# A change to a kernel

A Trainium2 kernel in Tile. Each change is traced through the code before it is run; then its result is given, and at the end why.

## The inputs

From the reference program:

~~~python
D_MODEL = 1024
BATCH = 1
SEQ = 1024
DEPTH = 2
DEC_BATCH = 1
DEC_SEQ = 64
PAST_LEN = 512
CHUNK = 64
N_MIXERS = 2
N_ATTN_LAYERS = (DEPTH + 1) // 2
N_SSM_LAYERS = DEPTH // 2
N_HEADS = 16
N_KV_HEADS = 4
HEAD_DIM = D_MODEL // N_HEADS
Q_PER_KV = N_HEADS // N_KV_HEADS
QKV_DIM = (N_HEADS + 2 * N_KV_HEADS) * HEAD_DIM
ROT_DIM = HEAD_DIM // 4
ROPE_THETA = 500000.0
WINDOW = 128
BAND_CHUNKS = WINDOW // CHUNK
GROUP_SIZE = 16
N_GROUPS = D_MODEL // GROUP_SIZE
STATE_DIM = 64
D_FF = 2816
CONV_WIDTH = 3
NORM_EPS = 1e-6
NEG_INF = -1e30
kernel_name = 'swa_sink_s5_convffn_stream_step'
_drawn_inputs = setup_inputs
def setup_inputs(seed: int = 0) -> dict:
    key = jax.random.key(seed)
    ks = iter(jax.random.split(key, 40))
    f32 = jnp.float32
    def nrm(shape, scale=1.0):
        return jax.random.normal(next(ks), shape, f32) * scale
    na, ns = N_ATTN_LAYERS, N_SSM_LAYERS
    win_rows = min(WINDOW, PAST_LEN)
    lam_im = jnp.pi * jnp.arange(STATE_DIM, dtype=f32)[None, None, :] + nrm((ns, N_GROUPS, STATE_DIM), 0.01)
    return {
        'x_prompt': nrm((BATCH, SEQ, D_MODEL)),
        'x_sample': nrm((DEC_BATCH, DEC_SEQ, D_MODEL)),
        'cache_k': nrm((na, DEC_BATCH, win_rows, N_KV_HEADS, HEAD_DIM)),
        'cache_v': nrm((na, DEC_BATCH, win_rows, N_KV_HEADS, HEAD_DIM)),
        'state_ssm_re': nrm((ns, DEC_BATCH, N_GROUPS, STATE_DIM), 0.5),
        'state_ssm_im': nrm((ns, DEC_BATCH, N_GROUPS, STATE_DIM), 0.5),
        'cache_conv': nrm((DEPTH, DEC_BATCH, CONV_WIDTH - 1, 2 * D_FF)),
        'g_pre_mix': 1.0 + nrm((DEPTH, D_MODEL), 0.05),
        'g_post_mix': 1.0 + nrm((DEPTH, D_MODEL), 0.05),
        'g_pre_ffn': 1.0 + nrm((DEPTH, D_MODEL), 0.05),
        'g_post_ffn': 1.0 + nrm((DEPTH, D_MODEL), 0.05),
        'w_qkv': nrm((na, D_MODEL, QKV_DIM), D_MODEL ** -0.5),
        'b_qkv': nrm((na, QKV_DIM), 0.02),
        'attn_sinks': nrm((na, N_HEADS), 0.5),
        'w_o': nrm((na, D_MODEL, D_MODEL), D_MODEL ** -0.5),
        'b_o': nrm((na, D_MODEL), 0.02),
        'ssm_lam_re': -0.5 + nrm((ns, N_GROUPS, STATE_DIM), 0.01),
        'ssm_lam_im': lam_im,
        'ssm_log_dt': jax.random.uniform(next(ks), (ns, N_GROUPS), f32, math.log(1e-3), math.log(1e-1)),
        'ssm_b_re': nrm((ns, N_GROUPS, STATE_DIM, GROUP_SIZE), (2 * GROUP_SIZE) ** -0.5),
        'ssm_b_im': nrm((ns, N_GROUPS, STATE_DIM, GROUP_SIZE), (2 * GROUP_SIZE) ** -0.5),
        'ssm_c_re': nrm((ns, N_GROUPS, GROUP_SIZE, STATE_DIM), (2 * STATE_DIM) ** -0.5),
        'ssm_c_im': nrm((ns, N_GROUPS, GROUP_SIZE, STATE_DIM), (2 * STATE_DIM) ** -0.5),
        'ssm_d': nrm((ns, D_MODEL)),
        'w_glu': nrm((ns, D_MODEL, 2 * D_MODEL), D_MODEL ** -0.5),
        'b_glu': nrm((ns, 2 * D_MODEL), 0.02),
        'w_up': nrm((DEPTH, D_MODEL, 2 * D_FF), D_MODEL ** -0.5),
        'conv_w': nrm((DEPTH, CONV_WIDTH, 2 * D_FF), CONV_WIDTH ** -0.5),
        'conv_b': nrm((DEPTH, 2 * D_FF), 0.02),
        'w_down': nrm((DEPTH, D_FF, D_MODEL), D_FF ** -0.5),
    }
def setup_inputs(seed=0):
    import zlib
    import numpy as np
    out = dict(_drawn_inputs(seed))
    spreads = {}
    factors = {'attn_sinks': 8.0, 'ssm_lam_re': 15.91, 'b_glu': 3.101}
    for name, (base, spread) in spreads.items():
        noise = np.random.default_rng([zlib.crc32(name.encode()), seed]).standard_normal(out[name].shape)
        drawn = base * np.exp(spread * noise) if base else spread * noise
        out[name] = jnp.asarray(drawn.astype(out[name].dtype))
    for name, factor in factors.items():
        out[name] = (out[name] * factor).astype(out[name].dtype)
    return out
~~~

## The kernel

This version passes the check below. Parts that the changes do not touch are left out, as marked.

~~~python
import math
from contextlib import ExitStack, contextmanager
import concourse.bass as bass
import concourse.tile as tile
from concourse import mybir
from concourse._compat import with_exitstack
F32 = mybir.dt.float32
F32R = mybir.dt.float32r
I32 = mybir.dt.int32
AF = mybir.ActivationFunctionType
ALU = mybir.AluOpType
AX = mybir.AxisListType
P = 128
D = 1024
KD = 8
SEQ, DEC, PAST = 1024, 64, 512
T = SEQ + DEC
BLK = [(0, 384), (384, 384), (768, 320)]
DFF = 2816
KF = DFF // P
MAGIC = 0x5F3759DF
AHEAD = 2
LOW = 1500
HIGH = 500
NC_ = 137
OBC, OCC, OTB = 128, 320, 576
PRM = 852
class Core:
    def __init__(self, ctx, tc, a):
        self.ctx, self.tc, self.nc, self.a = ctx, tc, tc.nc, a
        nc = self.nc
        pool = lambda n, **k: ctx.enter_context(tc.tile_pool(name=n, bufs=1, **k))
        self.ready, self.wsrc = [], [("w_qk", 8), ("w_qk", 9), ("w_v", 0), ("w_v", 1)] + [("w_qk", m) for m in range(KD)]
        self.wsrc += [("w_o", m) for m in range(KD)]
        for i in range(2):
            for c in range(KF // 2 + 1):
                if c < KF // 2:
                    self.wsrc += [("w_up", i, m + e) for m in (2 * c, 2 * c + 1) for e in (0, KF)]
                if c > 0:
                    self.wsrc += [("w_down", i, 2 * c - 2 + e) for e in range(2)]
            if i == 0:
                self.wsrc += [("w_glu", m + e) for m in range(KD) for e in (0, KD)]
        self.const = pool("const")
        self.wts = pool("wts")
        self.blk = pool("blk")
        self.yp = pool("yp")
        self.tmp = pool("tmp")
        self.small = pool("small")
        self.ps = pool("ps", space=bass.MemoryType.PSUM)
        self.dram = pool("dr", space=bass.MemoryType.DRAM)
        jp = self.col_minus_row()
        self.ident = self.const.tile([P, P], F32, name="ident")
        nc.vector.tensor_scalar(self.ident, jp, 0.0, None, op0=ALU.is_equal)
        self.ones = self.const.tile([P, 1], F32, name="ones")
        nc.vector.memset(self.ones, 1.0 / D)
        pp = a["pp"]
        self.pp = self.const.tile([P, pp.shape[1]], F32, name="ppt")
        nc.gpsimd.dma_start(self.pp, pp)
        self.nsnk = self.const.tile([P, 8], F32, name="nsnk")
        nc.vector.tensor_scalar(self.nsnk, self.pp[:, PPO["snk"]:PPO["snk"] + 8], -1.0, None, op0=ALU.mult)
    def col_minus_row(self):
        jp = self.t4([P, P], "jp", I32)
        self.nc.gpsimd.iota(jp, pattern=[[1, P]], base=0, channel_multiplier=-1)
        return jp
    def bt(self, pool, b, name, dt=F32):
        n = BLK[b][1]
        if b < 2:
            return pool.tile([P, KD, n], dt, name=name, tag=pool.name + "A", bufs=4 if pool is self.blk else 2)
        return pool.tile([P, KD, n], dt, name=name, tag=pool.name + "B", bufs=2 if pool is self.blk else 1)
    def t4(self, shape, name, dt=F32):
        return self.tmp.tile(shape, dt, name=name, tag="t4", bufs=5)
    def big(self, shape, name, dt=F32R):
        return self.wts.tile(shape, dt, name=name, tag="big", bufs=6)
    @contextmanager
    def later(self, n):
        p = self.tc.cur_priority
        self.tc.cur_priority = p + n
        yield
        self.tc.cur_priority = p
    @contextmanager
    def boundary(self):
        with self.tc.tile_pool(name="bd", bufs=1) as self.bd:
            yield
    def n2(self, n, name):
        return self.bd.tile([P, 2, n], F32, name=name, bufs=2)
    def pt(self, shape, name):
        return self.prep.tile(shape, F32, name=name, tag="pt", bufs=2)
    def mm_ps(self, name="mm"):
        return self.ps.tile([P, 512], F32, name=name, tag="mm", bufs=5)
    def sm_ps(self, name="sm"):
        return self.ps.tile([P, 512], F32, name=name, tag="sm", bufs=2)
    @staticmethod
    def staged(units, lag=1):
        live = []
        for u in units + [None] * 8:
            if u is not None:
                live.append(u)
            for v in list(reversed(live)):
                if next(v, StopIteration) is StopIteration:
                    live.remove(v)
    @staticmethod
    def tail_order(n, k):
        return [(m, b) for m in range(n - k) for b in range(3)] + [(m, b) for b in range(3) for m in range(n - k, n)]
    def unit(self, src):
        while len(self.wsrc) and len(self.ready) < 1 + AHEAD:
            x = self.wsrc.pop(0)
            self.ready.append((x, self.load_unit(x)))
        x, w = self.ready.pop(0)
        assert x is src or x == src, "order of use"
        return w
    def load_unit(self, src):
        nc = self.nc
        ap = self.a[src[0]]
        for i in src[1:]:
            ap = ap[i]
        raw = self.wts.tile([P, D], F32, name="raw", bufs=2)
        nc.sync.dma_start(raw, ap)
        w = self.big([P, 2, D], "whl")
        nc.scalar.activation(w[:, 0], raw, AF.Copy)
        nc.vector.tensor_sub(w[:, 1], raw, w[:, 0].bitcast(F32))
        return w
    def mm3(self, out, w, sl, xh, xl, start, stop):
        nc = self.nc
        nc.tensor.matmul(out, w[:, 0, sl], xl, start=start, stop=False)
        nc.tensor.matmul(out, w[:, 0, sl], xh, start=False, stop=False)
        nc.tensor.matmul(out, w[:, 1, sl], xh, start=False, stop=stop)
    def rstd(self, src, n, tag, extra=False, bcast=True):
        nc = self.nc
        acc = self.n2(n, tag)
        nc.scalar.activation(acc, src[:, 0:2], AF.Square)
        for q in range(1, 4):
            sq = self.n2(n, tag)
            nc.scalar.activation(sq, src[:, 2 * q:2 * q + 2], AF.Square)
            nc.vector.tensor_add(acc, acc, sq)
        p0 = self.tc.cur_priority
        self.tc.cur_priority = p0 - HIGH
        cuts = [(c, min(c + P, n)) for c in range(0, n, P)] + ([(n - P, n)] if extra else [])
        pr = self.ps.tile([P, 512], F32, name="pr", tag="sp", bufs=1) if tag == "sqa" else self.sm_ps("pr")
        st = pr[:, 384:]
        for i, (c, e) in enumerate(cuts):
            for h in range(2):
                nc.tensor.matmul(st[:e - c, i:i + 1], acc[:, h, c:e], self.ones, start=h == 0, stop=h == 1)
        nt = len(cuts)
        v = self.small.tile([P, 4, 4], F32, name="nv", bufs=2)
        x, hx, r, t = (v[:, i, :nt] for i in range(4))
        if n % P:
            nc.vector.memset(v, 1.0)
            k = n // P
            nc.vector.tensor_scalar(x[:, :k], st[:, :k], 1e-6, None, op0=ALU.add)
            nc.vector.tensor_scalar(x[:n % P, k:k + 1], st[:n % P, k:k + 1], 1e-6, None, op0=ALU.add)
            if extra:
                nc.vector.tensor_scalar(x[:, k + 1:], st[:, k + 1:nt], 1e-6, None, op0=ALU.add)
        else:
            nc.vector.tensor_scalar(x, st[:, :nt], 1e-6, None, op0=ALU.add)
        ri = r.bitcast(I32)
        nc.vector.tensor_scalar(ri, x.bitcast(I32), 1, None, op0=ALU.logical_shift_right)
        nc.vector.tensor_scalar(hx, x, -0.5, None, op0=ALU.mult)
        nc.vector.tensor_scalar(ri, ri, -1.0, float(MAGIC), op0=ALU.mult, op1=ALU.add)
        for _ in range(3):
            nc.vector.tensor_mul(t, r, r)
            nc.vector.tensor_mul(t, t, hx)
            nc.vector.scalar_tensor_tensor(r, t, 1.5, r, op0=ALU.add, op1=ALU.mult)
        for i, (c, e) in enumerate(cuts[:(n + P - 1) // P] if bcast else []):
            w = e - c
            nc.tensor.transpose(pr[:, c:e], r[:w, i:i + 1].to_broadcast([w, P]), self.ident[:w, :w])
        self.tc.cur_priority = p0
        return pr, r
    def pre_norm(self, xt, b, g, rb, extra=False):
        nc = self.nc
        t0, n = BLK[b]
        hh, hl = self.bt(self.blk, b, "hh", F32R), self.bt(self.blk, b, "hl", F32R)
        for k in range(KD):
            gk = g[:, k:k + 1]
            nc.scalar.activation(hh[:, k], xt[:, k], AF.Copy, scale=gk)
            nc.vector.scalar_tensor_tensor(hl[:, k], xt[:, k], gk, hh[:, k].bitcast(F32), op0=ALU.mult, op1=ALU.subtract)
        pr, r = self.rstd(xt, n, "sqb", extra)
        nc.scalar.activation(rb[:, t0:t0 + n], pr[:, :n], AF.Copy)
        return hh, hl, r
    def post_norm(self, y, b, g, xsrc):
        nc = self.nc
        n = BLK[b][1]
        pr, _ = self.rstd(y, n, "sqa")
        for q in range(4):
            xl = self.n2(n, "xl")
            nc.sync.dma_start(xl, xsrc[:, 2 * q:2 * q + 2])
            for k in range(2 * q, 2 * q + 2):
                nc.vector.scalar_tensor_tensor(y[:, k], y[:, k], g[:, k:k + 1], pr[:, :n], op0=ALU.mult, op1=ALU.mult)
            (nc.gpsimd if q % 2 or b < 2 else nc.vector).tensor_add(y[:, 2 * q:2 * q + 2], y[:, 2 * q:2 * q + 2], xl)
    def ffn(self, i, h, rb, after, side=None):
        nc, tc, a = self.nc, self.tc, self.a
        off = PPO
        cw = lambda j, m: self.pp[:, off["cw"] + (i * 3 + j) * 44 + m:off["cw"] + (i * 3 + j) * 44 + m + 1]
        cb = lambda m: self.pp[:, off["cb"] + i * 44 + m:off["cb"] + i * 44 + m + 1]
        y = [None] * 3
        cst = self.small.tile([P, 44, 2, 2], F32, name="cst", bufs=1)
        def up_start(m):
            w = self.unit(("w_up", i, m))
            u = self.t4([P, T + 4], "u")
            nc.vector.memset(u[:, 0:2], 0.0)
            c0 = off["cc"] + (i * 44 + m) * 2
            nc.vector.tensor_copy(u[:, SEQ + 2:SEQ + 4], self.pp[:, c0:c0 + 2])
            return w, u
        def up_block(w, u, b):
            t0, n = BLK[b]
            ps = self.mm_ps()
            for k in range(KD):
                self.mm3(ps[:, :n], w, slice(k * P, (k + 1) * P), h[b][0][:, k], h[b][1][:, k], k == 0, k == KD - 1)
            np_ = min(n, SEQ - t0)
            nc.vector.tensor_mul(u[:, t0 + 2:t0 + 2 + np_], rb[:, t0:t0 + np_], ps[:, :np_])
            if np_ < n:
                nc.vector.tensor_mul(u[:, SEQ + 4:], rb[:, SEQ:], ps[:, np_:n])
        def up_tile(m):
            if m in first:
                w, u = first.pop(m)
            else:
                w, u = up_start(m)
                for b in range(3):
                    up_block(w, u, b)
            nc.vector.tensor_copy(cst[:, m], bass.AP(tensor=u.tensor, offset=u[:, SEQ:SEQ + 2].offset,
                                                     ap=[u.ap[0], [T + 2 - SEQ, 2], [1, 2]]))
            t = self.t4([P, T + 2], "t")
            nc.scalar.activation(t, u[:, 0:T + 2], AF.Identity, bias=cb(m), scale=cw(0, m))
            nc.vector.scalar_tensor_tensor(t, u[:, 1:T + 3], cw(1, m), t, op0=ALU.mult, op1=ALU.add)
            nc.vector.scalar_tensor_tensor(t, u[:, 2:T + 4], cw(2, m), t, op0=ALU.mult, op1=ALU.add)
            return t
        def g_tile(f):
            ta = up_tile(f)
            nc.scalar.activation(ta, ta, AF.Gelu_apprx_tanh)
            tb = up_tile(KF + f)
            nc.vector.tensor_mul(ta[:, :SEQ], ta[:, :SEQ], tb[:, :SEQ])
            nc.vector.tensor_mul(ta[:, SEQ + 2:], ta[:, SEQ + 2:], tb[:, SEQ + 2:])
            gp = self.big([P, 2, T], "g")
            for s, d, n in ((0, 0, SEQ), (SEQ + 2, SEQ, DEC)):
                nc.scalar.activation(gp[:, 0, d:d + n], ta[:, s:s + n], AF.Copy)
                nc.vector.tensor_sub(gp[:, 1, d:d + n], ta[:, s:s + n], gp[:, 0, d:d + n].bitcast(F32))
            return gp
        def down(c, gs, last):
            ws = [self.unit(("w_down", i, 2 * c + k)) for k in range(2)]
            def part(b):
                t0, n = BLK[b]
                if c == 0:
                    y[b] = self.bt(self.yp, b, "y")
                for m in range(KD):
                    ps = self.mm_ps()
                    for k in range(2):
                        self.mm3(ps[:, :n], ws[k], slice(m * P, (m + 1) * P), gs[k][:, 0, t0:t0 + n], gs[k][:, 1, t0:t0 + n],
                                 k == 0, k == 1)
                    if c == 0:
                        nc.scalar.activation(y[b][:, m], ps[:, :n], AF.Copy)
                    else:
                        nc.vector.tensor_add(y[b][:, m], y[b][:, m], ps[:, :n])
                if last:
                    after(b, y[b])
            for b in range(3):
                part(b)
        first = {m: up_start(m) for m in (0, KF, 1)}
        for b in range(3):
            for w, u in first.values():
                up_block(w, u, b)
        prev = None
        for c in range(KF // 2):
            gs = []
            f_ = 2 * c
            for k in range(2):
                gs.append(g_tile(2 * c + k))
                for _ in range(1 if f_ + k < 3 else 2):
                    if side is not None:
                        with self.later(LOW):
                            next(side, None)
            if prev is not None:
                down(c - 1, prev, False)
            prev = gs
        nc.gpsimd.dma_start(a["o_conv"][i], cst.rearrange("p m s j -> p (m s j)"))
        if side is not None:
            for _ in side:
                pass
            self.hd = []
            self.pms = [self.ssm_pm(q) for q in range(6)]
        with self.boundary():
            down(KF // 2 - 1, prev, True)
    def attention(self, h, rb, after):
        nc, tc, a = self.nc, self.tc, self.a
        off = PPO
        with tc.tile_pool(name="at", bufs=1) as ap:
            kT = ap.tile([P, 2, T + P], F32, name="kT")
            vt = ap.tile([P, 10, 2 * P], F32, name="vt")
            cs = self.big([P, 2, T], "cs", F32)
            bv = self.t4([P, 2 * P], "bv")
            nc.gpsimd.dma_start(cs, a["rope"])
            nc.gpsimd.dma_start(bv, a["b_v"].to_broadcast([P, 2 * P]))
            nc.gpsimd.dma_start(kT[:, :, T:], a["cache_k"])
            nc.gpsimd.dma_start(vt[:, 9], a["cache_v"])
            swap = [i + 8 if i < 8 else i - 8 if i < 16 else i for i in range(32)]
            q = [None] * 3
            def rope_tile(m, dst):
                w = self.unit(("w_qk", m))
                for b, (t0, n) in enumerate(BLK):
                    ps = self.mm_ps()
                    for k in range(KD):
                        self.mm3(ps[:, :n], w, slice(k * P, (k + 1) * P), h[b][0][:, k], h[b][1][:, k], k == 0, k == KD - 1)
                    x = self.t4([P, 2, n], "rx")
                    bc = off["bqkv"] + m
                    nc.vector.tensor_mul(x[:, 0], rb[:, t0:t0 + n], ps[:, :n])
                    nc.scalar.activation(x[:, 0], x[:, 0], AF.Identity, bias=self.pp[:, bc:bc + 1])
                    nc.vector.stream_shuffle(x[:, 1], x[:, 0], swap)
                    nc.gpsimd.tensor_mul(x[:, 1], x[:, 1], cs[:, 1, t0:t0 + n])
                    nc.vector.tensor_mul(x[:, 0], x[:, 0], cs[:, 0, t0:t0 + n])
                    nc.vector.tensor_add(dst(b), x[:, 0], x[:, 1])
            for p in range(2):
                rope_tile(8 + p, lambda b: kT[:, p, BLK[b][0]:BLK[b][0] + BLK[b][1]])
            wv = [self.unit(("w_v", i)) for i in range(2)]
            for tt in range(9):
                b = min(tt // 3, 2)
                o = tt * P - BLK[b][0] if tt < 8 else BLK[2][1] - P
                ps = self.mm_ps()
                for k in range(KD):
                    w, s = wv[k // 4], slice((k % 4) * 256, (k % 4) * 256 + 256)
                    hh, hl = h[b][0][:, k, o:o + P], h[b][1][:, k, o:o + P]
                    nc.tensor.matmul(ps[:, :256], hl, w[:, 0, s], start=k == 0, stop=False)
                    nc.tensor.matmul(ps[:, :256], hh, w[:, 0, s], start=False, stop=False)
                    nc.tensor.matmul(ps[:, :256], hh, w[:, 1, s], start=False, stop=k == KD - 1)
                i = tt - 3 * b if tt < 8 else 3
                nc.vector.scalar_tensor_tensor(vt[:, tt], ps[:, :256], h[b][2][:, i:i + 1], bv, op0=ALU.mult, op1=ALU.add)
            for p in range(2):
                nc.gpsimd.dma_start(a["o_kp"][:, p], kT[:, p, SEQ - P:SEQ])
                nc.gpsimd.dma_start(a["o_ks"][:, p, :64], kT[:, p, T + 64:])
                nc.gpsimd.dma_start(a["o_ks"][:, p, 64:], kT[:, p, SEQ:T])
            nc.gpsimd.dma_start(a["o_vp"], vt[:, 7])
            nc.gpsimd.dma_start(a["o_vs"][:64], vt[64:, 9])
            nc.gpsimd.dma_start(a["o_vs"][64:], vt[64:, 8])
            for b in range(3):
                q[b] = self.bt(self.yp, b, "q")
            for m in range(8):
                rope_tile(m, lambda b: q[b][:, m])
            oh = [None] * 3
            def scores(c, p):
                b = min(c // 6, 2)
                t0 = c * 64 - BLK[b][0]
                odd = c == 16 or c % 2 == 1
                nk = 64 * min(c + 1, 3) if c < 16 else 192
                k0 = max(c - 2, 0) * 64 if c < 16 else SEQ
                if c == 16:
                    tiles = [8, 9]
                elif odd:
                    tiles = [(c - 3) // 2, (c - 1) // 2]
                else:
                    tiles = [(c - 2) // 2, c // 2]
                first = 1 if c < 2 else 0
                qb = self.t4([P, 4, 2, 64], "qb")
                nc.gpsimd.memset(qb[:64, :, 1], 0.0)
                nc.gpsimd.memset(qb[64:, :, 0], 0.0)
                nc.vector.tensor_copy(qb[:64, :, 0], q[b][:64, p * 4:p * 4 + 4, t0:t0 + 64])
                nc.vector.tensor_copy(qb[64:, :, 1], q[b][64:, p * 4:p * 4 + 4, t0:t0 + 64])
                bg = self.big([P, 2, D], "ptT", F32)
                pt = bg[:, 0].rearrange("q (j e k) -> q j e k", j=4, e=4)
                tT = bg[:, 1].rearrange("k (i c) -> k i c", i=2)
                if odd:
                    if c != 1:
                        nc.gpsimd.memset(pt[:, :, 0], 0.0)
                    e0 = 4 - nk // 64
                else:
                    nc.gpsimd.memset(pt[:, :, 3], 0.0)
                    e0 = 3 - nk // 64
                s4 = self.small.tile([P, 5, 4], F32, name="s4", bufs=3)
                mx, nm, sm, es, rr = (s4[:, i] for i in range(5))
                sps = []
                for jj in range(2):
                    ps = self.mm_ps("sps")[:, :2 * nk].rearrange("q (j k) -> q j k", j=2)
                    for j in range(2):
                        nc.tensor.matmul(ps[:, j], qb[:, 2 * jj + j].rearrange("d a q -> d (a q)"), kT[:, p, k0:k0 + nk],
                                         start=True, stop=True)
                    nc.vector.tensor_reduce(mx[:, 2 * jj:2 * jj + 2], ps, axis=AX.X, op=ALU.max)
                    sps.append(ps)
                snk = self.pp[:, off["snk"] + p * 4:off["snk"] + p * 4 + 4]
                nc.vector.scalar_tensor_tensor(nm, mx, -0.125, self.nsnk[:, p * 4:p * 4 + 4], op0=ALU.mult, op1=ALU.min)
                nc.vector.tensor_add(es, snk, nm)
                for j in range(4):
                    nc.scalar.activation(pt[:, j, e0:e0 + nk // 64].rearrange("q e k -> q (e k)"), sps[j // 2][:, j % 2], AF.Exp,
                                         bias=nm[:, j:j + 1], scale=0.125, accum_out=sm[:, j:j + 1])
                nc.scalar.activation(es, es, AF.Exp)
                yield
                nc.vector.tensor_add(sm, sm, es)
                nc.vector.reciprocal(rr, sm)
                pv = pt[:, :, e0:e0 + nk // 64].rearrange("q j e k -> q j (e k)")
                nc.vector.tensor_mul(pv, pv, rr[:, :, None].to_broadcast([P, 4, nk]))
                for i in range(first, 2):
                    ps = self.mm_ps("tps")
                    for j in range(4):
                        nc.tensor.transpose(ps[:, j * P:(j + 1) * P], pt[:, j, 2 * i:2 * i + 2].rearrange("q e k -> q (e k)"),
                                            self.ident)
                    if i == 0:
# ... lines 392 to 396 left out
                for e in range(2):
                    for i in range(first, 2):
                        nc.tensor.matmul(po[64 * e:64 * e + 64, :256],
                                         vt[:, tiles[i], (2 * p + e) * 64:(2 * p + e) * 64 + 64],
                                         tT[:, i].rearrange("k (j a q) -> k a j q", j=4, a=2)[:, e], start=i == first, stop=i == 1)
# ... lines 402 to 424 left out
    def ssm_setup(self):
        nc, a = self.nc, self.a
        NG = 64
        self.prm = self.dram.tile([P, NG, PRM], F32, name="prm")
        self.kd = self.dram.tile([NG * 32, 15, 16], F32, name="kd")
        self.sd = self.dram.tile([P, NG, 2, 16], F32, name="sd")
        self.cf = self.const.tile([P, 5, NG], F32, name="cf")
        self.sg = self.const.tile([P, 2], F32, name="sg")
        nc.vector.memset(self.sg[:64, 0:1], -1.0)
        nc.vector.memset(self.sg[64:, 0:1], 1.0)
        nc.vector.memset(self.sg[:64, 1:2], 1.0)
        nc.vector.memset(self.sg[64:, 1:2], -1.0)
    def ssm_small(self):
        nc, a = self.nc, self.a
        V = nc.vector
        NG = 64
        ta = self.prep.tile([P, 4, 2, 138], F32, name="tab").rearrange("p a b c -> p (a b c)")[:, :12 * NG].rearrange("p (a g) -> p a g", a=12)
        tb = self.prep.tile([P, 4, P], F32, name="t2").rearrange("p a b -> p (a b)")[:, :4 * NG].rearrange("p (a g) -> p a g", a=4)
# ... lines 443 to 447 left out
        MUL, ADD, SUB = ALU.mult, ALU.add, ALU.subtract
        def exp(out, x):
            big = 12582912.0 + 127.0
            ts(T1, x, 1.4426950408889634, MUL, big, ADD)
            ts(T2, T1, big, SUB)
            V.scalar_tensor_tensor(T3, T2, -0.693145751953125, x, op0=MUL, op1=ADD)
            V.scalar_tensor_tensor(T3, T2, -1.42860677e-6, T3, op0=MUL, op1=ADD)
            V.tensor_scalar(T1.bitcast(I32), T1.bitcast(I32), 23, None, op0=ALU.logical_shift_left)
            ts(T2, T3, 1.0 / 40320, MUL)
            for k in range(7, 0, -1):
                V.scalar_tensor_tensor(T2, T2, 1.0 / math.factorial(k), T3, op0=ADD, op1=MUL)
            V.scalar_tensor_tensor(out, T2, 1.0, T1, op0=ADD, op1=MUL)
# ... lines 460 to 528 left out
    def ssm_chunk(self, q):
        nc, a = self.nc, self.a
        G, V = nc.gpsimd, nc.vector
# ... lines 532 to 538 left out
        bc = self.prep.tile([P, 4, 160], F32, name="bc", bufs=1)
        pw = self.prep.tile([P, 4, 2, 16], F32, name="pw")
# ... lines 541 to 546 left out
        t2 = self.prep.tile([P, 4, P], F32, name="t2")
# ... lines 548 to 569 left out
        for e in range(4):
            r = slice(32 * e, 32 * e + 32)
            nc.tensor.matmul(kps[r, 0:16], bb[:, e], ca[:, e], start=True, stop=True)
            nc.tensor.matmul(kps[r, 16:P], bb[:, e], v4(pp[:, :, 0])[:, e].rearrange("p i t -> p t i")[:, 0:7], start=True, stop=True)
        kt = self.prep.tile([P, P + 16], F32, name="kt")
        dm = kt[:, P:]
# ... lines 576 to 589 left out
        for e in range(4):
            nc.tensor.transpose(wps[:, e * P:e * P + P], w[:, e], self.ident)
        b3 = self.pt([P, 4, 192], "b3")
        wv = wps.rearrange("p (g n) -> p g n", g=4)
# ... lines 594 to 596 left out
        tab = self.prep.tile([P, 4, 2, 138], F32, name="tab")
# ... lines 598 to 614 left out
    def ssm_toeplitz(self, q):
        nc = self.nc
        tl, tp = self.pt([P, 8, P], "tl"), self.pt([P, 8, P], "tp")
        kd = self.kd
        for s in range(8):
            src = bass.AP(tensor=kd.tensor, offset=kd[8 * q * 32:8 * q * 32 + 1, 7 - s].offset, ap=[[240, 16], [7680, 8], [1, P]])
            dst = tl.rearrange("(j s) g f -> j s g f", s=8)[:, s]
            nc.sync.dma_start(dst, src)
        nc.scalar.activation(tp.rearrange("p g (i t) -> p g i t", i=16), tl.rearrange("p g (t i) -> p g i t", i=16), AF.Copy)
        nc.sync.dma_start(self.prm[:, 8 * q:8 * q + 8, 0:P], tp)
    def ssm_prep(self):
        self.prep_ctx = self.tc.tile_pool(name="prep", bufs=1)
# ... lines 627 to 637 left out
    def ssm_norm(self, xt, b, g):
# ... lines 639 to 642 left out
        hd = self.dram.tile([D, 8, nb], F32, name=f"hd{b}")
# ... lines 644 to 666 left out
        ps = self.sm_ps("rs")
        ex = self.ex
        nt = (n + P - 1) // P
        for i in range(nt):
            w = min(P, n - i * P)
            nc.vector.tensor_scalar(ex[:w, 16 * i:16 * i + w // 8], self.dsel[:w, :w // 8], r[:w, i:i + 1], None, op0=ALU.mult)
            nc.tensor.matmul(ps[:, 16 * i:16 * i + w // 8], self.lsel[:w], ex[:w, 16 * i:16 * i + w // 8], start=True, stop=True)
        if b < 2:
            nc.scalar.activation(self.rs[:, 48 * b:48 * b + 48], ps[:, :48], AF.Copy)
# ... lines 676 to 678 left out
    def ssm_load(self, b):
# ... lines 680 to 682 left out
        for i, ng in enumerate((22, 22, 18, 2)):
            if b == 0:
                if i < 3:
                    u = self.yp.tile([P, ng, NC_], F32, name="U", tag="ypA" if i < 2 else "ypB", bufs=2 if i < 2 else 1)
                else:
                    u = self.sp.tile([P, ng, NC_], F32, name="U3")
# ... lines 689 to 691 left out
            o += ng
            (nc.vector if b == 2 or i % 2 else nc.gpsimd).tensor_mul(u, u, self.rs[:, None, c0:c0 + nb].to_broadcast([P, ng, nb]))
    def ssm_pm(self, q):
        tag, n = (("blkA", 4) if q % 3 < 2 else ("blkB", 2)) if q < 6 else ("big", 6)
        pool = self.blk if q < 6 else self.wts
        pm = pool.tile([P, 2, PRM], F32, name="pm", tag=tag, bufs=n)
        self.nc.sync.dma_start(pm, self.prm[:, 2 * q:2 * q + 2])
        return pm
    def ssm(self, after):
        nc, tc, a = self.nc, self.tc, self.a
        off = PPO
        yd = self.dram.tile([D, 8, NC_], F32, name="yd")
        zh, zl = [None] * 3, [None] * 3
        with tc.tile_pool(name="ss", bufs=1) as sp:
# ... lines 706 to 708 left out
            U = [u[:, g] for u in self.up for g in range(u.shape[1])]
            h0 = sp.tile([P, 64], F32, name="h0")
            nc.gpsimd.dma_start(h0, a["s_h0"])
            fin = sp.tile([P, 2, 64, 2], F32, name="fin")
            ys = [None]
            def batch(q):
# ... lines 715 to 718 left out
                for e in range(2):
                    nc.tensor.matmul(v2(p1)[:, e], pm[:, e, OBC:OBC + P], U[2 * q + e], start=True, stop=True)
                    nc.tensor.matmul(v2(p2)[:, e], pm[:, e, OBC + 64:OBC + 192], U[2 * q + e], start=True, stop=True)
                wk = sp.tile([P, 2, 274], F32, name="wk", bufs=3)
                A, t = v2(wk[:, 0]), v2(wk[:, 1])
# ... lines 724 to 727 left out
                gt = sp.tile([P, 3, 2, 138], F32, name="gt", bufs=3)
# ... lines 729 to 738 left out
                for o in range(2):
                    x = gt[:, 1 + o, :, 128:138]
                    nc.gpsimd.tensor_copy(fin[:, o, 2 * q:2 * q + 2], bass.AP(tensor=x.tensor, offset=x.offset, ap=[x.ap[0], [138, 2], [9, 2]]))
                yield
                p3 = self.sm_ps("p3")
                for e in range(2):
                    nc.tensor.matmul(v2(p3)[:, e], pm[:, e, 0:P], U[2 * q + e], start=True, stop=False)
                    nc.tensor.matmul(v2(p3)[:, e], pm[:, e, OCC:OCC + P], gc[:, e, 0:NC_], start=False, stop=False)
                    nc.tensor.matmul(v2(p3)[:, e], pm[:, e, OCC + P:OCC + 2 * P], gs[:, e, 0:NC_], start=False, stop=True)
                if q % 4 == 0:
                    ys[0] = self.t4([P, 8, NC_], "ys")
# ... lines 750 to 770 left out
            ps = self.sm_ps("fps")
            nc.tensor.matmul(ps[:, :P], perm, fin[:, 1].rearrange("p g s -> p (g s)"), start=True, stop=True)
            fo = sp.tile([P, P], F32, name="fo")
            nc.vector.tensor_add(fo, fin[:, 0].rearrange("p g s -> p (g s)"), ps[:, :P])
# ... lines 775 to 795 left out
PPO = {}
def pp_layout():
    o = 0
    for n, w in (("g", 64), ("snk", 8), ("bqkv", 10), ("bo", 8), ("bglu", 16), ("cw", 2 * 3 * 44), ("cb", 88), ("cc", 176)):
        PPO[n] = o
        o += w
    return o
PPW = pp_layout()
def host_inputs(z):
# ... lines 805 to 840 left out
    cr, ci = (f(z[n])[0].transpose(2, 0, 1) for n in ("ssm_c_re", "ssm_c_im"))
    st = lambda u, v: np.concatenate([u, v], 0)
    dd = np.broadcast_to(f(z["ssm_d"]).reshape(1, 64, 16), (P, 64, 16))
    out["s_bc"] = np.ascontiguousarray(np.concatenate([st(br, bi), st(bi, br), st(cr, ci), st(ci, cr), dd], 2))
    out["s_h0"] = np.ascontiguousarray(np.concatenate([f(z["state_ssm_re"])[0, 0].T, f(z["state_ssm_im"])[0, 0].T], 0))
    out["w_glu"] = unit(f(z["w_glu"])[0])
    out["rope"] = rope.reshape(P, 2, T)
    return out
OUTS = {"o_y": (P, KD, T), "o_conv": (2, P, 176), "o_kp": (P, 2, P), "o_ks": (P, 2, P), "o_vp": (P, 256), "o_vs": (P, 256), "o_st": (P, P)}
def build(tc, a):
    nc = tc.nc
    with ExitStack() as ctx:
# ... lines 853 to 856 left out
        xd = [c.dram.tile([P, KD, T], F32, name=f"x{i}") for i in range(3)]
# ... lines 858 to 869 left out
            def f(b, y):
                c.post_norm(y, b, g(post), xs[b])
                nc.sync.dma_start(xo[b], y)
                if pre == 4:
                    c.ssm_norm(y, b, g(pre))
                elif pre is not None:
                    if b == 0:
                        rb.append(c.t4([P, T], "rb"))
                    nxt[b] = c.pre_norm(y, b, g(pre), rb[0])
# ... lines 879 to 887 left out
def kernel(**inputs):
# ... lines 889 to 893 left out
    a = {k: nc.dram_tensor("in_" + k, v.shape, F32, kind="ExternalInput").ap() for k, v in arr.items()}
    for k, s in OUTS.items():
        a[k] = nc.dram_tensor("out_" + k, s, F32, kind="ExternalOutput").ap()
    with tile.TileContext(nc, schedule_with_timeline_sim=True) as tc:
        build(tc, a)
    r = _run(nc, [{"in_" + k: v for k, v in arr.items()}], core_ids=[0]).results[0]
    y = np.ascontiguousarray(r["out_o_y"].transpose(1, 0, 2).reshape(D, T).T)
    kk = lambda n: np.ascontiguousarray(r[n].transpose(2, 1, 0)).reshape(1, 1, P, 4, 64)
    vv = lambda n: r[n].reshape(1, 1, P, 4, 64)
    st = lambda h, j: np.ascontiguousarray(r["out_o_st"].reshape(2, 64, 64, 2)[h, :, :, j].T)[None, None]
    cv = r["out_o_conv"].reshape(2, P, 44, 2, 2).transpose(3, 0, 4, 2, 1).reshape(2, 2, 1, 2, 5632)
    return (y[None, :SEQ], y[None, SEQ:], kk("out_o_kp"), vv("out_o_vp"), kk("out_o_ks"), vv("out_o_vs"),
            st(0, 0), st(1, 0), st(0, 1), st(1, 1), cv[0], cv[1])
~~~

## The check

Each version is built for the chip and then run in the instruction-level simulator with its race detector on. The run must end, and the outputs must be finite and agree with the reference within bounds. A version can fail by a data race, a semaphore race, a deadlock, NaN or inf, wrong values, a read of memory that it has not written, or a refusal by the build. The simulator fills memory that was never written with NaN and refuses most reads of bytes that still belong to an earlier tile. Tile gives a tile its slot at its first write; tiles of one tag take their slots in the order in which the code first writes them, while other ready work may be reordered; a deadlock over slots is found when the kernel is built.

## Change 1, to the kernel above

~~~diff
--- before.py
+++ after.py
@@ -132,16 +132,16 @@
             sq = self.n2(n, tag)
             nc.scalar.activation(sq, src[:, 2 * q:2 * q + 2], AF.Square)
             nc.vector.tensor_add(acc, acc, sq)
+        nc.vector.tensor_add(acc[:, 0], acc[:, 0], acc[:, 1])
         p0 = self.tc.cur_priority
         self.tc.cur_priority = p0 - HIGH
         cuts = [(c, min(c + P, n)) for c in range(0, n, P)] + ([(n - P, n)] if extra else [])
         pr = self.ps.tile([P, 512], F32, name="pr", tag="sp", bufs=1) if tag == "sqa" else self.sm_ps("pr")
         st = pr[:, 384:]
         for i, (c, e) in enumerate(cuts):
-            for h in range(2):
-                nc.tensor.matmul(st[:e - c, i:i + 1], acc[:, h, c:e], self.ones, start=h == 0, stop=h == 1)
+            nc.tensor.matmul(st[:e - c, i:i + 1], acc[:, 0, c:e], self.ones, start=True, stop=True)
         nt = len(cuts)
-        v = self.small.tile([P, 4, 4], F32, name="nv", bufs=2)
+        v = self.small.tile([P, 4, 4], F32, name="nv" + tag, bufs=1 if tag == "sqa" else 3)
         x, hx, r, t = (v[:, i, :nt] for i in range(4))
         if n % P:
             nc.vector.memset(v, 1.0)
@@ -185,7 +185,7 @@
             nc.sync.dma_start(xl, xsrc[:, 2 * q:2 * q + 2])
             for k in range(2 * q, 2 * q + 2):
                 nc.vector.scalar_tensor_tensor(y[:, k], y[:, k], g[:, k:k + 1], pr[:, :n], op0=ALU.mult, op1=ALU.mult)
-            (nc.gpsimd if q % 2 or b < 2 else nc.vector).tensor_add(y[:, 2 * q:2 * q + 2], y[:, 2 * q:2 * q + 2], xl)
+            (nc.vector if q % 2 else nc.gpsimd).tensor_add(y[:, 2 * q:2 * q + 2], y[:, 2 * q:2 * q + 2], xl)
     def ffn(self, i, h, rb, after, side=None):
         nc, tc, a = self.nc, self.tc, self.a
         off = PPO
~~~

### Trace

1. The diff, in order.
 - `rstd`: a new `nc.vector.tensor_add(acc[:, 0], acc[:, 0], acc[:, 1])` in the `n2` tile (pool `bd`, tag from the default name, bufs=2).
 - `rstd`: the two accumulating matmuls per cut become one, with `start=True, stop=True`, into `st[:e - c, i:i + 1]`.
 - `rstd`: the tile `nv` (tag `nv`, bufs=2) becomes `nvsqa` with bufs=1 or `nvsqb` with bufs=3 in pool `small`.
 - `post_norm`: the residual add goes to GpSimd for q = 0, 2 and to Vector for q = 1, 3, in every block.

2. The sum of squares. `acc` is [P, 2, n]; after q = 1..3, half 0 holds k = 0,2,4,6 and half 1 holds k = 1,3,5,7. The new add writes half 0 in place, with equal shapes [128, n]. The old pair of matmuls summed `acc[:, 0]` and `acc[:, 1]` over the partitions with `ones` = 1/1024. One matmul over the folded half gives the same mean, differing only in rounding. The operands are fp32 in SBUF, both starting at partition 0. The in-place element-by-element overlap is exact, so no shifted element is read.

3. Does the new add come before the matmul reads it? It stands before the priority change, and the matmul reads `acc[:, 0, c:e]`, so a RAW dependency through the tile is recorded. Priority -500 cannot pass a dependency. The add also depends on the last accumulation into `acc`.

4. PSUM bits. For n = 384, cuts are (0,128), (128,256), (256,384), at columns 384, 385, 386 of one bank. Each matmul has `start=True`, which clears the bank's bits but leaves the data, and each writes its own column. No later non-start matmul follows in that group, so nothing accumulates on cleared bits. For n = 320 with extra: cuts (0,128), (128,256), (256,320), (192,320); widths 128, 128, 64, 128 and columns 0..3. The third writes only 64 partitions of its column; the reader takes `st[:n % P, k:k + 1]` = 64 rows, k = 2. The fourth is read as `st[:, 3:4]` on 128 rows, all written.

5. The tile `v`. Its name was "nv" for both tags; the name now gives the default tag only if no tag is passed. Tags become `nvsqa` and `nvsqb`. Size [P,4,4] fp32 is 64 bytes per partition; slots go from 2 to 4, which adds 128 bytes. Can `small` still fit? The total cannot be formed from the printed lines, and this growth is small; the risk stays slight.

6. Lifetime of `nvsqb`. `pre_norm` returns `r`, which `attention` uses as `h[b][2][:, i:i + 1]` in the `vt` step, for three blocks. Under the old tag with bufs=2, could three r live at once? For the block sequence in `f`, each later norm would reuse the slot of an earlier r that has no reader left. The first-layer caller is left out, but `attention` reads `h[0][2]`, `h[1][2]` and `h[2][2]` after all three are passed in. With bufs=2 a third r would need the first released, and its readers come later: that would be a deadlock if r were kept as is.

7. The passing code has bufs=2, so the omitted first caller may copy r or use another tile; those lines are unseen. The new count of 3 holds three r without any release, so it is no tighter for `sqb`. In later stages, `nxt[b]` keeps r unread, and `ssm_norm` reads r in its `tensor_scalar` on `ex`; whichever tag it passes, its use ends in the same call.

8. `nvsqa` with bufs=1. `post_norm` drops r: `pr, _ = self.rstd(y, n, "sqa")`. The last reader of v is the transpose in the same call. Block 1's v is first written after block 0's transposes. Do those transposes wait on anything of block 1? They write `pr` of tag `sp`, bufs=1, taken at block 0's matmul. Block 1's `pr` already waits for block 0's `scalar_tensor_tensor` reads, which come after those transposes. For n = 320, `memset(v, 1.0)` is v's first write; it waits for block 1's transposes, all earlier in code. No cycle arises.

9. Mixed order of tags: separating tags removes the sqa-after-sqb coupling, so no slot order is added. If `ssm_norm` passes another tag it gets 3 slots of its own, another 192 bytes before padding.

10. `post_norm` adds. Does GpSimd touch PSUM? Operands are `y` (pool `yp`) and `xl` (pool `bd`), both SBUF. q = 0 and 2 were on GpSimd already for b < 2, and for b = 2 even q moves from Vector to GpSimd while odd q goes the other way. Cross-engine dependencies on `y[:, 2q:2q+2]` are tracked by Tile. A Vector-to-GpSimd wait is generated from the tile access, and the port sharing costs only time.

11. The tile `xl`: two slots; q = 2 takes one that is released, q = 0's after the GpSimd add or q = 1's after the Vector add. The DMA waits on that reader. The store `nc.sync.dma_start(xo[b], y)` waits for all four adds.

12. Weighing: the riskiest access is the single-slot `nvsqa`, closed by the discarded r and by the transposes being its last readers within the call. The remaining doubt is a slight space growth. The forecast is a pass.

Verdict before the run: it passes the check (chance of passing: 91 in 100).

### Result

The version passed the check.

## Why change 1 passed

A near version deadlocked:

~~~text
DeadlockException: Deadlock detected!
Tile nvsqb_191 (needed by I-192, InstTensorScalarPtr from kernel.py::154) is waiting for a slot of tag 'nvsqb' (without tag= or offset=, a tile's tag is its name) of pool 'small' (bufs=1); all of that tag's slots are held by nvsqb_134.
Tile mm_513 (needed by I-514, InstMatmult from kernel.py::319) is waiting for a slot of tag 'mm' (without tag= or offset=, a tile's tag is its name) of pool 'ps' (bufs=5); all of that tag's slots are held by mm_338, mm_370, mm_407, mm_439, mm_471.
[cut]
~~~

From that version to this one:

~~~diff
--- before.py
+++ after.py
@@ -142,5 +142,5 @@
             nc.tensor.matmul(st[:e - c, i:i + 1], acc[:, 0, c:e], self.ones, start=True, stop=True)
         nt = len(cuts)
-        v = self.small.tile([P, 4, 4], F32, name="nv" + tag, bufs=1)
+        v = self.small.tile([P, 4, 4], F32, name="nv" + tag, bufs=1 if tag == "sqa" else 3)
         x, hx, r, t = (v[:, i, :nt] for i in range(4))
         if n % P:
~~~

The fragile place is the statistics tile that `pre_norm` returns. After `rstd`'s own transposes, that `r` is read only in the `vt` step of `attention` through `h[b][2][:, i:i + 1]`, after `rope_tile(8)` and `rope_tile(9)`, and those need `rb` from every block.

In the near version `nvsqb` had one slot. `nvsqb_191` could not be written while `nvsqb_134` awaited its `vt` readers, so block 1's `rb` never came. The message then shows all five `mm` slots held and `mm_513` waiting. The spacing of the ids fits, likely, blocks 1 and 2 of tile 8 and blocks 0 to 2 of tile 9, with `mm_513` as the first `vt` tile. Tile 9's block 0 is likely held because its `rx` tile, tag `t4`, must be first written after tile 8's `rx` tiles. So the `vt` matmul that would free `nvsqb_134` gets no slot.

`bufs=1 if tag == "sqa" else 3` gives each block's `r` a slot, so no norm waits for `vt`. The `nvsqa` case keeps one slot because `pr, _ = self.rstd(y, n, "sqa")` drops `r`. The deciding rule, stated by the check and the message: a tile waits at its first write until a slot of its tag is free.

On a chip. No chip run of this version is shown, and a pass in the simulator leaves that open.

The trace in hindsight. The forecast was right. Step 7 decided it: three slots hold three `r` "without any release". Step 6 is false where it says that bufs=2 "would be a deadlock if r were kept as is": `pre_norm` returns `r` uncopied, and the earlier kernel passes with two slots. By the same count only block 2's `rb` would wait, likely holding four of five `mm` slots (tile 8's block 2 and tile 9's three), and the fifth serves `vt` tiles 0 to 2, which release block 0's `r`. Step 7's idea that a caller "may copy r or use another tile" was a guess at left-out lines. Step 12 is false in calling "the single-slot `nvsqa`" the riskiest access: it is `nvsqb`. The pass settles step 5's doubt about space.

To carry over. When a change splits a slot tag or alters its bufs, count how many returned tiles stay live until a late reader, and check whether that reader needs a slot, such as one of tag `mm`, held by work waiting on the next tile of the changed tag.
